# A change to a kernel

A Trainium2 kernel in Tile for eight cores. Each change is traced through the code before it is run; then its result is given, and at the end why.

## The inputs

From the reference program:

~~~python
D_MODEL = 2048
BATCH = 1
SEQ = 256
DEPTH = 2
N_MIXERS = 2
GLA_HEADS = 4
GLA_DK = D_MODEL // 2
GLA_DV = D_MODEL
GLA_DK_HEAD = GLA_DK // GLA_HEADS
GLA_DV_HEAD = GLA_DV // GLA_HEADS
GLA_RANK = 16
GLA_TAU = 16.0
GLA_CHUNK = 64
FOX_HEADS = 16
FOX_HEAD_DIM = D_MODEL // FOX_HEADS
FOX_Q_BLOCK = 128
D_FF = 5632
CONV_WIDTH = 3
NORM_EPS = 1e-6
MOD_SCALE = 0.1
kernel_name = "hybrid_gla_fox_convffn_adaln"
_drawn_inputs = setup_float32
def setup_float32(seed: int = 0) -> dict:
    key = jax.random.key(0)
    ks = jax.random.split(key, 24)
    n_gla = (DEPTH + 1) // 2
    n_fox = DEPTH // 2
    f32 = jnp.float32
    def w(k, shape, fan_in, scale=1.0):
        return (scale * fan_in ** -0.5) * jax.random.normal(k, shape, f32)
    def gain(k, shape):
        return 1.0 + 0.05 * jax.random.normal(k, shape, f32)
    gla_in = 2 * GLA_DK + 2 * GLA_DV + GLA_RANK
    fox_in = 4 * D_MODEL + FOX_HEADS
    return {
        "x": jax.random.normal(ks[0], (BATCH, SEQ, D_MODEL), f32),
        "c": jax.random.normal(ks[1], (BATCH, D_MODEL), f32),
        "w_mod": w(ks[2], (DEPTH, D_MODEL, 6 * D_MODEL), D_MODEL, MOD_SCALE),
        "b_mod": 0.02 * jax.random.normal(ks[3], (DEPTH, 6 * D_MODEL), f32),
        "norm_mix": gain(ks[4], (DEPTH, D_MODEL)),
        "norm_ffn": gain(ks[5], (DEPTH, D_MODEL)),
        "gla_w_in": w(ks[6], (n_gla, D_MODEL, gla_in), D_MODEL),
        "gla_w_gate": w(ks[7], (n_gla, GLA_RANK, GLA_DK), GLA_RANK),
        "gla_b_gate": 0.1 * jax.random.normal(ks[8], (n_gla, GLA_DK), f32),
        "gla_norm": gain(ks[9], (n_gla, GLA_DV)),
        "gla_w_out": w(ks[10], (n_gla, GLA_DV, D_MODEL), GLA_DV),
        "fox_w_in": w(ks[11], (n_fox, D_MODEL, fox_in), D_MODEL),
        "fox_b_f": 3.0 + 0.5 * jax.random.normal(ks[12], (n_fox, FOX_HEADS), f32),
        "fox_q_norm": gain(ks[13], (n_fox, FOX_HEAD_DIM)),
        "fox_k_norm": gain(ks[14], (n_fox, FOX_HEAD_DIM)),
        "fox_w_out": w(ks[15], (n_fox, D_MODEL, D_MODEL), D_MODEL),
        "ffn_w_up": w(ks[16], (DEPTH, D_MODEL, 2 * D_FF), D_MODEL),
        "ffn_conv_w": w(ks[17], (DEPTH, CONV_WIDTH, 2 * D_FF), CONV_WIDTH),
        "ffn_conv_b": 0.02 * jax.random.normal(ks[18], (DEPTH, 2 * D_FF), f32),
        "ffn_w_down": w(ks[19], (DEPTH, D_FF, D_MODEL), D_FF),
        "norm_final": gain(ks[20], (D_MODEL,)),
    }
def setup_float32(seed=0):
    import zlib
    import numpy as np
    out = dict(_drawn_inputs(seed))
    spreads = {}
    factors = {'fox_q_norm': 8.0, 'fox_k_norm': 8.0, 'ffn_conv_b': 3.043}
    for name, (base, spread) in spreads.items():
        noise = np.random.default_rng([zlib.crc32(name.encode()), seed]).standard_normal(out[name].shape)
        drawn = base * np.exp(spread * noise) if base else spread * noise
        out[name] = __import__('jax').numpy.asarray(drawn.astype(out[name].dtype))
    for name, factor in factors.items():
        out[name] = (out[name] * factor).astype(out[name].dtype)
    return out
def setup_inputs():
    return {k: jnp.asarray(v).astype(jnp.bfloat16) for k, v in setup_float32(0).items()}
~~~

## The kernel

This version passes the check below. Parts that the changes do not touch are left out, as marked.

~~~python
import numpy as np
import ml_dtypes
from concourse import mybir, bass
F32 = mybir.dt.float32
BF = mybir.dt.bfloat16
AF = mybir.ActivationFunctionType
OP = mybir.AluOpType
ALL8 = ("core_a", "core_b", "hbm")
HEAD4 = ("core_a", "core_b")
EPS = 1e-6
GROUPS = [list(range(8))]
T = 128
def input_shard_spec():
    return {
        "x": (None, None, ALL8),
        "norm_mix": (None, ALL8),
        "norm_ffn": (None, ALL8),
        "norm_final": (ALL8,),
        "gla_norm": (None, ALL8),
        "gla_w_gate": (None, None, HEAD4),
        "gla_b_gate": (None, HEAD4),
        "gla_w_out": (None, ALL8, None),
        "fox_w_out": (None, ALL8, None),
        "fox_b_f": (None, ALL8),
        "ffn_w_down": (None, ALL8, None),
    }
KINDS = "th" + "t" + "rth" * 2 + "rth" + "rt" + "r"
ORDER = "010101010101010101010101010101"
class PS:
    def __init__(self, tile, bank):
        self.tile, self.bank = tile, bank
    def __getitem__(self, k):
        return self.tile[k]
class Thread:
    def __init__(self, gen, prio):
        self.gen, self.prio, self.cond, self.fin = gen, prio, lambda: 0, 0.0
class Clocked:
    def __init__(self, k, eng, fixed, per):
        self._k, self._e, self._fixed, self._per, self.free, self._last = k, eng, fixed, per, 0.0, None
    def __getattr__(self, name):
        f = getattr(self._e, name)
        if name in ("dma_start", "partition_id", "preload_act_table_set"):
            return f
        def call(out, *a, **kw):
            n = int(np.prod(out.shape[1:]))
            th, k = self._k.cur, self._k
            dep = th.fin if k.last_eng is not self else 0.0
            start = max(self.free, k.t, dep)
            self.free = start + self._fixed + self._per * n + (150 if "scale" in kw and not isinstance(kw["scale"], float) else 0)
            th.fin = max(th.fin, self.free + 120)
            k.last_eng = self
            return f(out, *a, **kw)
        return call
class Proxy:
    def __init__(self, nc, vector, scalar):
        self._nc, self.vector, self.scalar = nc, vector, scalar
    def __getattr__(self, name):
        return getattr(self._nc, name)
class K:
    NB = 8
    WINDOW = 3
    NS = {"w4": 15, "up": 8, "dnr": 1, "wa": 1}
    def __init__(self, tc, ins, outs):
        nc = tc.nc
        self.cur, self.last_eng = Thread(None, 0), None
        self.dve, self.act_e = Clocked(self, nc.vector, 110, 1.04), Clocked(self, nc.scalar, 110, 0.83)
        self.tc, self.nc, self.ins, self.out = tc, Proxy(nc, self.dve, self.act_e), ins, outs[0]
        self.wd = []
        self.t = 0.0
        self.ev = {}
        self.free_banks = list(range(self.NB))
        self.pool_free, self.dma_free = 0.0, 2400.0
        self.W, self.slot, self.cnt = {}, {}, {}
        self.left, self.fins, self.used = {}, {}, {}
    def drive(self, threads):
        while threads:
            best, nxt = None, None
            for th in threads:
                w = th.cond()
                if w is None:
                    continue
                if w <= self.t:
                    if best is None or th.prio < best.prio:
                        best = th
                elif nxt is None or w < nxt:
                    nxt = w
            if best is None:
                if nxt is None:
                    raise RuntimeError("no thread can run")
                self.t = nxt
                continue
            self.cur, self.last_eng = best, None
            try:
                r = next(best.gen)
            except StopIteration:
                threads.remove(best)
                continue
            best.cond = lambda: 0
            if not isinstance(r, tuple):
                self.t += r
                best.fin = self.t + 120
            elif r[0] == "lat":
                best.cond = lambda w=self.t + r[1]: w
            elif r[0] == "fin":
                best.cond = lambda w=best.fin: w
            elif r[0] == "spawn":
                th = Thread(r[1], r[2])
                th.fin = best.fin
                threads.append(th)
            elif r[0] == "until":
                best.cond = lambda w=r[1]: w
            elif r[0] == "ev":
                best.cond = lambda n=r[1]: self.ev.get(n)
            elif r[0] == "pr":
                best.prio = r[1]
            elif r[0] == "bank":
                best.cond = lambda n=r[1]: 0 if len(self.free_banks) >= n else None
    def set(self, name, lat=0):
        self.ev[name] = self.t + lat
    def set_fin(self, name):
        self.ev[name] = self.cur.fin
    def room(self, *engs):
        while max(e.free for e in engs) > self.t + 200:
            yield ("until", max(e.free for e in engs) - 200)
    def ps(self, shape, dtype, name, keep=0):
        yield ("bank", 1 + keep)
        b = self.free_banks.pop(0)
        t = self.pp.tile(shape, dtype, tag=f"ps{b}", name=name, bufs=1)
        t_ = PS(t, b)
        return t_
    def rel(self, *tiles):
        for t in tiles:
            self.free_banks.append(t.bank)
    def wload(self, out, in_):
        if out.shape[0] == 128 and len(out.shape) == 3 and out.shape[1] == 8:
            for j in (0, 4):
                self.wload1(out[:, j:j + 4], in_[:, j:j + 4])
        elif len(out.shape) == 2 and out.shape[1] == 2048:
            for j in (0, 1024):
                self.wload1(out[:, j:j + 1024], in_[:, j:j + 1024])
        else:
            self.wload1(out, in_)
    def wload1(self, out, in_):
        d = self.nc.sync.dma_start(out=out, in_=in_)
        if len(self.wd) >= self.WINDOW:
            self.tc.add_manual_dep(
                d.ins, self.wd[-self.WINDOW].ins.name,
                mybir.DependencyInfo(mybir.DependencyClass.Sync, mybir.DependencyReason.DATA),
                reason="stream window")
        self.wd.append(d)
        return d
    def loader(self):
        for key, tag, shape, src in self.loads():
            i = self.cnt.get(tag, 0)
            self.cnt[tag] = i + 1
            n = self.NS[tag]
            if i >= n:
                yield ("ev", f"free:{tag}:{i - n}")
            if tag == "dnr":
                t, dst = self.dnr, self.dnr[0:64, :]
            elif tag == "wa":
                t = self.wa
                dst = t[:, :, 0:16] if i == 0 else t[:, :, 0:2]
            else:
                t = self.wp.tile(shape, BF, tag=f"{tag}{i % n}", name=key, bufs=1)
                dst = t[:]
            if tag == "up":
                dst = t[:].rearrange("p k (g c) -> p k g c", g=2)
                for j in range(2):
                    self.wload(dst[:, j], src(j))
            else:
                self.wload(dst, src)
            self.W[key], self.slot[key] = t, f"free:{tag}:{i}"
            size = 2 * 128 * int(np.prod(shape[1:]))
            self.dma_free = max(self.dma_free, self.t + 1400) + size / 330
            self.ev["w:" + key] = self.dma_free + 1500
            for _ in range(2):
                if self.late_fns and key[0] in "io":
                    self.late_fns.pop(0)()
                    if not self.late_fns:
                        self.ev["late"] = self.dma_free + 2000
            yield ("lat", 0)
    def wfree(self, *keys, users=2):
        for k in keys:
            n = self.used[k] = self.used.get(k, 0) + 1
            if n == users:
                self.ev[self.slot[k]] = self.t
    def loads(self):
        ins, pid, hid = self.ins, self.pid, self.hid
        def mod(l, i):
            src = ins["w_mod"][l, :, bass.ds(pid * 256 + 2048 * i, 256)].rearrange("(p k) c -> p k c", k=16)
            for h in range(2):
                yield f"m{l}{i}{h}", "w4", [128, 8, 256], src[:, 8 * h:8 * h + 8, :]
        def cols(w, col, name):
            src = w[:, bass.ds(col, 256)].rearrange("(k p) c -> p k c", p=128)
            for h in range(2):
                yield f"{name}{h}", "w4", [128, 8, 256], src[:, 8 * h:8 * h + 8, :]
        def out(w, name):
            for k in range(2):
                yield f"{name}{k}", "w4", [128, 2048], w[128 * k:128 * k + 128, :]
        for l in range(2):
            yield from mod(l, 0)
            yield from mod(l, 1)
            if l == 0:
                wi = ins["gla_w_in"][0]
                yield "wa0", "wa", [128, 16, 16], wi[:, 6144:6160].rearrange("(k p) c -> p k c", p=128)
                base = [hid * 256, hid * 256 + 1024, pid * 256 + 2048, pid * 256 + 4096]
            else:
                wi = ins["fox_w_in"][0]
                yield "wa1", "wa", [128, 16, 2], wi[:, bass.ds(pid * 2 + 8192, 2)].rearrange("(k p) c -> p k c", p=128)
                base = [pid * 256 + 2048 * i for i in range(4)]
            for i in (3, 2, 0, 1):
                yield from cols(wi, base[i], f"i{l}{i}")
# ... lines 214 to 226 left out
    def setup(self, cp, pp):
        nc, ins = self.nc, self.ins
        pid = nc.sync.partition_id()
        self.pid = pid
# ... lines 231 to 241 left out
        cb = cp.tile([128, 640], BF, name="cb")
        q.dma_start(out=cb[:], in_=nc.inline_tensor(cst, name="cst_bf")[:, :])
        ct = cp.tile([128, 16], BF, name="ct")
        q.dma_start(out=ct[:], in_=ins["c"][0, :].rearrange("(p k) -> p k", p=128))
        xt = self.apool.tile([128, 2, 256], BF, tag="Sb00", name="xt", bufs=1)
        q.dma_start(out=xt[:], in_=ins["x"][0].rearrange("(h p) d -> p h d", p=128))
        R = 14
        rows = cp.tile([R, 256], BF, name="rows")
        q.dma_start(out=rows[0:2, :], in_=ins["norm_mix"][:, :])
        apid = nc.scalar.partition_id()
        q.dma_start(out=rows[2:14, :],
                    in_=ins["b_mod"].rearrange("l (i d) -> (l i) d", i=6)[:, bass.ds(apid * 256, 256)])
        tb = np.zeros((8, 128), np.float32)
        for r in range(8):
            for p in range(8):
                tb[r, p] = float(p // 2 == r // 2)
        tbl = nc.inline_tensor(tb, name="cst_sel")
        nc.scalar.preload_act_table_set("natural_log_exp_and_others")
        self.ident, self.neg, self.bd = cb[:, 0:128], cb[:, 128:256], cb[:, 256:384]
        self.selh = [cb[:, 384:512], cb[:, 512:640]]
        self.onesb = cp.tile([128, 128], BF, name="onesb")
        nc.vector.memset(self.onesb[:], 1.0)
        self.onesf = cp.tile([128, 128], F32, name="onesf")
        nc.vector.memset(self.onesf[:], 1.0)
        self.epst = cp.tile([128, 1], F32, name="epst")
        nc.vector.memset(self.epst[:], EPS)
        e = cp.tile([128, 16], F32, name="ce")
        nc.scalar.activation(e[:], ct[:], AF.Exp, scale=-1.0)
        self.cond = cp.tile([128, 16], BF, name="cond")
        self.sig_tail(e[:])
        self.xs = [cp.tile([128, 2, T], F32, name=f"xs{i}") for i in range(2)]
        for h in range(2):
            pt = pp.tile([128, 2, T], BF, tag=f"ps{h}", name="ptx", bufs=1)
            for b in range(2):
                nc.tensor.transpose(pt[:, b, :], xt[:, h, 128 * b:128 * b + 128], self.ident)
            nc.vector.tensor_copy(self.xs[h][:], pt[:])
        nc.vector.tensor_tensor(self.cond[:], ct[:], e[:], OP.mult)
        cols = cp.tile([128, 2, R], F32, name="cols")
        pt = pp.tile([128, 2, R], BF, tag="ps2", name="ptc", bufs=1)
        for b in range(2):
            nc.tensor.transpose(pt[:, b, :], rows[:, 128 * b:128 * b + 128], self.ident[0:R, 0:R])
        nc.vector.tensor_copy(cols[:], pt[:])
        self.cols0 = cols
        cols1 = cp.tile([128, 2, R], F32, name="cols1")
        nc.vector.tensor_scalar(cols1[:], cols[:], 1.0, None, OP.add)
        self.cols1 = cols1
        late = cp.tile([8, 256], BF, name="late")
        nc.vector.memset(late[:], 0.0)
        q = nc.sync
        selc = cp.tile([128, 1], F32, name="selc")
        d = lambda o, i: lambda: q.dma_start(out=o, in_=i)
        fns = [
            d(late[0:1, :], ins["gla_b_gate"][:, :]),
            d(late[1:2, :], ins["gla_norm"][:, :]),
            lambda: q.dma_start(out=self.wg[0:16, :], in_=ins["gla_w_gate"][0]),
            lambda: q.dma_start(out=selc[:], in_=tbl[bass.ds(pid, 1), :].rearrange("o p -> p o")),
            d(late[2:4, :], ins["norm_ffn"][:, :]),
            d(late[4:5, :], ins["norm_final"][:].rearrange("(o d) -> o d", o=1)),
            d(late[5:6, 0:128], ins["fox_q_norm"][:, :]),
            d(late[6:7, 0:128], ins["fox_k_norm"][:, :]),
            d(late[7:8, 0:2], ins["fox_b_f"][:, :]),
        ]
        crow = []
        for l in range(2):
            cr = self.apool.tile([4, 1408], BF, tag=f"ysend{l}", name=f"cr{l}", bufs=1)
            fns.append(lambda cr=cr, l=l: q.dma_start(
                out=cr[0:3, :].rearrange("w (g c) -> w g c", g=2),
                in_=ins["ffn_conv_w"][l].rearrange("w (g c) -> w g c", g=2)[:, :, bass.ds(pid * 704, 704)]))
            fns.append(lambda cr=cr, l=l: q.dma_start(
                out=cr[3:4, :].rearrange("w (g c) -> w g c", g=2),
                in_=ins["ffn_conv_b"][l:l + 1].rearrange("w (g c) -> w g c", g=2)[:, :, bass.ds(pid * 704, 704)]))
            crow.append(cr)
        self.late, self.late_fns = (selc, late, crow), fns
        self.srow = [cp.tile([128, T], F32, name=f"srow{i}") for i in range(2)]
        for r_ in self.srow:
            nc.gpsimd.memset(r_[:], 0.0)
        self.nsr = 0
        self.wa = cp.tile([128, 16, 128], BF, name="wa")
        nc.gpsimd.memset(self.wa[:], 0.0)
        self.wg = cp.tile([128, 256], BF, name="wg")
        nc.gpsimd.memset(self.wg[:], 0.0)
        self.act = [cp.tile([128, 6, T], BF, name=f"act{i}") for i in range(2)]
        for a in self.act:
            nc.gpsimd.memset(a[:, 5, :], 0.0)
        self.dnr = cp.tile([128, 2048], BF, name="dnr")
        nc.gpsimd.memset(self.dnr[:], 0.0)
        self.ncum = [cp.tile([128, 256], BF, name=f"ncum{i}") for i in range(2)]
        for a in self.ncum:
            nc.gpsimd.memset(a[:], 0.0)
    def late_setup(self):
        nc, cp = self.nc, self.cp
        yield ("ev", "late")
        selc, late, crow = self.late
        self.scanm = cp.tile([128, 256], F32, name="scanm")
        nc.vector.memset(self.scanm[:], 1.0)
        for i in range(4):
            nc.vector.memset(self.scanm[:, 64 * i:64 * i + 1], 0.0)
        self.self_ = cp.tile([128, 128], F32, name="self_")
        nc.vector.tensor_scalar(self.self_[:], self.onesf[:], selc[:, 0:1], None, OP.mult)
        cols = cp.tile([128, 2, 8], F32, name="cols_late")
        pt = yield from self.ps([128, 2, 8], BF, "ptl")
        for b in range(2):
            nc.tensor.transpose(pt[:, b, :], late[:, 128 * b:128 * b + 128], self.ident[0:8, 0:8])
        nc.vector.tensor_copy(cols[:], pt[:])
        self.rel(pt)
        self.cols = cols
        qg = cp.tile([128, 1], F32, name="qg")
        nc.vector.tensor_scalar(qg[:], cols[:, 0, 5:6], 128 ** -0.5, None, OP.mult)
        self.qg = qg
        self.cols_bf = cols[:, 0, 7:8]
        self.cw = []
        for l in range(2):
            cm = cp.tile([4, 2, 64], BF, name=f"cm{l}")
            nc.vector.tensor_copy(cm[:], self.mixed(crow[l][:]))
            pt = yield from self.ps([128, 11, 4], BF, "ptw")
            for blk in range(11):
                src = self.blkcols(crow[l][:], blk) if blk < 10 else cm[:].rearrange("p g c -> p (g c)")
                nc.tensor.transpose(pt[:, blk, :], src, self.ident[0:4, 0:4])
            w = cp.tile([128, 11, 4], F32, name=f"cw{l}")
            nc.vector.tensor_copy(w[:], pt[:])
            self.rel(pt)
            self.cw.append(w)
        self.set("late2")
    @staticmethod
    def blkcols(ap, blk):
        if blk < 5:
            return ap[:, 128 * blk:128 * blk + 128]
        if blk < 10:
            o = 704 + 128 * (blk - 5)
            return ap[:, o:o + 128]
        return None
    def sig_tail(self, e):
        self.nc.scalar.activation(e, e, AF.Ln, bias=1.0)
        self.nc.scalar.activation(e, e, AF.Exp, scale=-1.0)
    @staticmethod
    def mixed(ap):
        return ap.rearrange("p (g c) -> p g c", g=2)[:, :, 640:704]
    def open_next(self):
        if self.nopen == len(ORDER):
            return
        X = int(ORDER[self.nopen])
        kind = self.kinds[X].pop(0)
        self.nopen += 1
        dst = {"t": self.srow[X][0:8, :], "r": self.recv[X][:], "h": self.h[X][:].rearrange("p s b t -> p s (b t)")}[kind]
        cm = self.tc.collective(replica_groups=GROUPS, shared_outs=[dst], sems=1)
        self.opened = X, kind, dst, cm, cm.__enter__()
    def coll(self, X, kind, src, **kw):
        while self.opened[0] != X:
            yield ("ev", f"coll{self.nopen}")
        _, k, dst, cm, cc = self.opened
        assert k == kind, (k, kind)
        (recv,) = cc.sems
        inc = cc.remote_dma_broadcast_einops(dst, src, remote_sem=recv, **kw)
        cc.wait_inc(recv, inc, acquire=[dst])
        cm.__exit__(None, None, None)
        size = 50 if kind == "t" else 1500
        t = max(self.t, self.pool_free + 750) + 400
        t = t + max(0, min(self.dma_free - t, 2000)) + size
        self.dma_free = max(self.dma_free, self.t) + size
        self.pool_free = t + 450
        self.cur.fin = self.pool_free
        self.set(f"coll{self.nopen}")
        self.open_next()
        yield ("until", self.cur.fin)
    def mods(self):
        nc = self.nc
        for l in range(2):
            for i, kind in enumerate(("sh", "scm", "g", "sh", "scf", "g")):
                p = None
                keys = [f"m{l}{i}{h}" for h in range(2)]
                if (l, i) == (0, 2):
                    yield ("ev", "late2")
                yield ("ev", "w:" + keys[1])
                p = yield from self.ps([128, 2], F32, "pmod", 1)
                for b in range(2):
                    for k in range(16):
                        nc.tensor.matmul(p[:, b:b + 1], self.W[keys[k // 8]][:, k % 8, 128 * b:128 * b + 128],
                                         self.cond[:, k:k + 1], start=k == 0, stop=k == 15)
                yield 950
                self.wfree(*keys, users=1)
                r = self.cp.tile([128, 2], F32, name=f"mod{l}{i}")
                base = (self.cols0 if kind == "sh" else self.cols1)[:, :, 2 + 6 * l + i]
                nc.vector.tensor_tensor(r[:], p[:], base, OP.add)
                if kind.startswith("sc"):
                    gain = self.cols0[:, :, l] if kind == "scm" else self.cols[:, :, 2 + l]
                    r2 = self.cp.tile([128, 2], F32, name=f"modg{l}{i}")
                    nc.vector.tensor_tensor(r2[:], r[:], gain, OP.mult)
                    r = r2
                self.rel(p)
                self.mod[l, i] = r
                self.set_fin(f"mod{l}{i}")
    def rstd(self, X, sq, selm, n):
# ... lines 434 to 439 left out
        row = ap.tile([1, T], F32, tag=f"row{X}", name="row", bufs=1)
# ... lines 441 to 449 left out
        rs = ap.tile([128, T], F32, tag=f"rs{X}", name="rs", bufs=1)
# ... lines 451 to 455 left out
    def norm(self, X):
        nc, ap = self.nc, self.apool
        xs = self.xs[X]
        sq = ap.tile([128, 2, T], BF, tag=f"sq{X}", name="sq", bufs=1)
        nc.vector.tensor_tensor(sq[:], xs[:], xs[:], OP.mult)
        yield ("fin",)
        rs = yield from self.rstd(X, sq, self.onesf, 2048)
        xn = ap.tile([128, 2, T], F32, tag=f"xn{X}", name="xn", bufs=1)
        nc.vector.tensor_tensor(xn[:], xs[:], rs[:].unsqueeze(1).to_broadcast([128, 2, T]), OP.mult)
        return xn
    def norm_ag(self, X, l, i):
# ... lines 467 to 474 left out
        pay = ap.tile([128, 2, T + 2], BF, tag=f"pay{X}", name="pay", bufs=1)
# ... lines 476 to 502 left out
    def proj_out(self, X, lhs, rhs, nk, wkeys):
        nc = self.nc
        ys = self.apool.tile([128, 16, T], BF, tag=f"ysend{X}", name="ysend", bufs=1)
        yield ("pr", 2)
        for k in wkeys:
            yield ("ev", "w:" + k)
        for g in range(4):
            ps = yield from self.ps([128, 4, T], F32, "pout", 1)
            for j in range(4):
                m = 4 * g + j
                for k in range(nk):
                    nc.tensor.matmul(ps[:, j, :], lhs(k, m), rhs(k), start=k == 0, stop=k == nk - 1)
            yield 4 * nk * 68
            if g % 2:
                nc.scalar.copy(ys[:, 4 * g:4 * g + 4, :], ps[:])
            else:
                nc.vector.tensor_copy(ys[:, 4 * g:4 * g + 4, :], ps[:])
            self.rel(ps)
        self.wfree(*wkeys)
        yield ("pr", 1)
        yield ("fin",)
        return ys
    def inproj(self, X, l, h):
        nc = self.nc
        yield ("pr", 10 + 4 * l + X)
        mv = lambda k: h[:, k // 2, k % 2, 2:]
        w = lambda i, k: self.W[f"i{l}{i}{k // 8}"][:, k % 8, :]
        done = lambda i: self.wfree(f"i{l}{i}0", f"i{l}{i}1")
        pa = yield from self.ps([128, T], F32, "pa", 2)
        yield ("ev", f"w:wa{l}")
        for k in range(16):
            nc.tensor.matmul(pa[:], self.W[f"wa{l}"][:, k, :], mv(k), start=k == 0, stop=k == 15)
        yield 1090
        self.wfree(f"wa{l}")
        self.set(f"pa{l}{X}", 100)
        yield ("ev", f"w:i{l}31")
        pra = yield from self.ps([128, 2, T], F32, "pra", 2)
        for b in range(2):
            for k in range(16):
                nc.tensor.matmul(pra[:, b, :], w(3, k)[:, 128 * b:128 * b + 128], mv(k), start=k == 0, stop=k == 15)
            yield 1090
        done(3)
        yield ("ev", f"w:i{l}21")
        pv = yield from self.ps([128, 256], F32, "pv", 2)
        for hh in range(2):
            for k in range(8 * hh, 8 * hh + 8):
                nc.tensor.matmul(pv[:], mv(k), w(2, k), start=k == 0, stop=k == 15)
            yield 1070
        done(2)
        if l == 0:
            v = self.apool.tile([128, 256], BF, tag=f"v{X}", name="v", bufs=1)
        else:
            v = self.vx[X]
        nc.scalar.copy(v[:], pv[:])
        self.rel(pv)
        pqk = yield from self.ps([128, 4, T], F32, "pqk", 2)
        for i in range(4):
            if i % 2 == 0:
                yield ("ev", f"w:i{l}{i // 2}1")
            for k in range(16):
                nc.tensor.matmul(pqk[:, i, :], w(i // 2, k)[:, 128 * (i % 2):128 * (i % 2) + 128], mv(k),
                                 start=k == 0, stop=k == 15)
            yield 1090
            if i % 2:
                done(i // 2)
        yield ("pr", 1)
        return pqk, pra, pa, v
    def gla(self, X, l, h):
        nc, ap = self.nc, self.apool
        yield ("ev", "late2")
        pqk, pra, pa, v = yield from self.inproj(X, l, h)
        if X == 1:
            yield ("ev", f"mix{l}0")
        aT = ap.tile([128, T], BF, tag="aT", name="aT", bufs=1)
        nc.scalar.copy(aT[:], pa[:])
        self.rel(pa)
        f2 = lambda n: ap.tile([128, 2, T], F32, tag="f" + n, name=n, bufs=1)
        fl = lambda t: t[:].rearrange("p b t -> p (b t)")
        er = f2("er")
        nc.scalar.activation(er[:], pra[:, 0:2, :], AF.Exp, scale=-1.0)
        yield ("fin",)
        pz = yield from self.ps([128, 2, T], F32, "pz")
        for b in range(2):
            nc.tensor.matmul(pz[:, b, :], self.wg[:, 128 * b:128 * b + 128], aT[:], start=True, stop=True)
        yield 200
        yield ("fin",)
# ... lines 589 to 599 left out
        nc.vector.tensor_tensor(ls[:], mn[:], ab[:], OP.subtract)
        nc.vector.tensor_tensor_scan(fl(cs), self.scanm[:], fl(ls), 0.0, OP.mult, OP.add)
        c4 = cs[:].rearrange("p b (n c) -> p (b n) c", c=64)
        eb, enb, ed = f2("eb"), f2("enb"), f2("ed")
# ... lines 604 to 609 left out
        dec = ap.tile([128, 4, 1], F32, tag="dec", name="dec", bufs=1)
        nc.scalar.activation(dec[:], c4[:, :, 63:64], AF.Exp, scale=1.0 / 16)
        b2 = lambda n: ap.tile([128, 2, T], BF, tag="b" + n, name=n, bufs=1)
# ... lines 613 to 627 left out
        am = ap.tile([128, T], BF, tag="am", name="am", bufs=1)
        kT = ap.tile([128, 256], BF, tag="kT", name="kT", bufs=1)
# ... lines 630 to 636 left out
        for n in range(2):
# ... lines 638 to 644 left out
            S = ap.tile([128, 2, 256], F32, tag=f"S{n}", name="S", bufs=1)
            if X == 0 and n == 0:
                nc.vector.tensor_copy(S[:], pkv[:])
            else:
                for kb in range(2):
                    nc.vector.scalar_tensor_tensor(S[:, kb, :], self.S[:, kb, :], dec[:, 2 * kb + n, :], pkv[:, kb, :],
                                                   OP.mult, OP.add)
            self.rel(pkv)
            self.S = S
            sb = ap.tile([128, 2, 256], BF, tag=f"Sb{X}{n}", name="Sb", bufs=1)
# ... lines 655 to 660 left out
        for d in range(2):
            last = [(n, kb) for n in range(2) if n in Sb for kb in range(2)]
            nc.tensor.matmul(po[:, d, :], v[:, 128 * d:128 * d + 128], am[:], start=True, stop=False)
            for i, (n, kb) in enumerate(last):
                nc.tensor.matmul(po[:, d, 64 * n:64 * n + 64], Sb[n][:, kb, 128 * d:128 * d + 128],
                                 qd[:, kb, 64 * n:64 * n + 64], start=False, stop=i == len(last) - 1)
        yield 500
        yield ("fin",)
        sq = ap.tile([128, 2, T], BF, tag=f"sq{X}", name="sqo", bufs=1)
        nc.scalar.activation(sq[:], po[:], AF.Square)
        o1 = er
        for d in range(2):
            nc.vector.scalar_tensor_tensor(o1[:, d, :], po[:, d, :], self.cols[:, d, 1:2], sr[:, d, :], OP.mult, OP.mult)
        self.rel(po)
        yield ("fin",)
        rs = yield from self.rstd(X, sq, self.self_, 512)
        og = b2(f"og{X}")
        nc.vector.tensor_tensor(og[:], o1[:], rs[:].unsqueeze(1).to_broadcast([128, 2, T]), OP.mult)
        self.set(f"mix{l}{X}")
        yield ("fin",)
        wo = lambda k, m: self.W[f"o{l}{k}"][:, 128 * m:128 * m + 128]
        return (yield from self.proj_out(X, wo, lambda k: og[:, k, :], 2, [f"o{l}0", f"o{l}1"]))
    def fox(self, X, l, h):
        nc, ap = self.nc, self.apool
        yield ("ev", "late2")
        pqk, pra, pa, v = yield from self.inproj(X, l, h)
        if X == 1:
            yield ("ev", f"mix{l}0")
        share = {"sqk": "fab", "qh": "fmn", "ql": "fcs", "rsk": "S0", "qk": "S1"}
        b4 = lambda n: ap.tile([128, 4, T], BF, tag=share[n], name=n, bufs=1)
        f4 = lambda n: ap.tile([128, 4, T], F32, tag=share[n], name=n, bufs=1)
        f1 = lambda n: ap.tile([2, T], F32, tag="f" + n, name=n, bufs=1)
        ab, mn, cum = f1("lab"), f1("lmn"), f1(f"fcum{X}")
        bfc = self.cols_bf[0:2]
        sq = b4("sqk")
        nc.scalar.activation(sq[:], pqk[:], AF.Square)
        nc.scalar.activation(ab[:], pa[0:2, :], AF.Abs, bias=bfc)
        nc.vector.tensor_scalar(mn[:], pa[0:2, :], bfc, 0.0, OP.add, OP.min)
        nc.scalar.activation(ab[:], ab[:], AF.Exp, scale=-1.0)
        nc.scalar.activation(ab[:], ab[:], AF.Ln, bias=1.0)
        self.rel(pa)
        yield ("fin",)
        pss = yield from self.ps([128, 4, T], F32, "pss")
# ... lines 704 to 707 left out
        nc.vector.tensor_tensor(mn[:], ab[:], mn[:], OP.subtract)
        init = 0.0 if X == 0 else self.cum[:, T - 1:T]
        nc.vector.tensor_tensor_scan(cum[:], self.onesf[0:2, :], mn[:], init, OP.mult, OP.add)
        self.cum = cum
        ks = slice(T * X, T * X + T)
# ... lines 713 to 732 left out
        S = T * (X + 1)
# ... lines 734 to 744 left out
        er = ap.tile([128, 2, T], F32, tag="fer", name="eg", bufs=1)
        nc.scalar.activation(er[:], pra[:, 0:2, :], AF.Exp, scale=-1.0)
        self.rel(pra)
        nm = ap.tile([128, 2], F32, tag="nm", name="nm", bufs=1)
        nc.vector.tensor_reduce(nm[:], pl[:, :, 0:S], mybir.AxisListType.X, OP.max, negate=True)
        yield ("fin",)
        p = ap.tile([128, 2, 256], F32, tag="S0", name="p", bufs=1)
        sm = ap.tile([128, 2], F32, tag="sm", name="sm", bufs=1)
# ... lines 753 to 756 left out
        rc = ap.tile([128, 2], F32, tag="rc", name="rc", bufs=1)
        nc.vector.reciprocal(rc[:], sm[:])
        pn = ap.tile([128, 2, 256], BF, tag="feb", name="pn", bufs=1)
        for hd in range(2):
            nc.vector.tensor_scalar(pn[:, hd, 0:S], p[:, hd, 0:S], rc[:, hd:hd + 1], None, OP.mult)
        self.sig_tail(er[:])
        yield ("fin",)
# ... lines 764 to 769 left out
        pT = ap.tile([128, 2, 2, T], BF, tag="fenb", name="pT", bufs=1)
# ... lines 771 to 780 left out
        og = ap.tile([128, 2, T], BF, tag=f"bog{X}", name="ogf", bufs=1)
        nc.vector.tensor_tensor(og[:], po[:], er[:], OP.mult)
        self.rel(po)
        self.set(f"mix{l}{X}")
        yield ("fin",)
        wo = lambda k, m: self.W[f"o{l}{k}"][:, 128 * m:128 * m + 128]
        return (yield from self.proj_out(X, wo, lambda k: og[:, k, :], 2, [f"o{l}0", f"o{l}1"]))
    def conv(self, X, l, g, blks, ps, G, V):
        nc, ap, cw, act = self.nc, self.apool, self.cw[l], self.act[X]
        def silu(b0, b1, pa=slice(0, 128)):
            g_ = G[pa, b0:b1, :]
            E = ap.tile([128, 3, T], F32, tag="E", name="E", bufs=2)
            e = E[pa, 0:b1 - b0, :]
            nc.scalar.activation(e, g_, AF.Exp, scale=-1.0)
            self.sig_tail(e)
            yield ("fin",)
            nc.vector.tensor_tensor(g_, g_, e, OP.mult)
        def mul(b0, b1, pa=slice(0, 128)):
            nc.vector.tensor_tensor(act[pa, b0:b1, :], V[pa, b0:b1, :], G[pa, b0:b1, :], OP.mult)
        if g:
            yield ("ev", f"conv{l}{X}{g - 1}")
        u = ap.tile([128, 3, T + 2], F32, tag="u", name="u", bufs=2)
        nc.scalar.copy(u[:, 0:len(blks)], ps[:, 0:len(blks)])
        ts = []
        for j, blk in enumerate(blks):
            t = ap.tile([128, T], F32, tag="t", name="t", bufs=3)
            nc.scalar.activation(t[:], ps[:, j, 2:], AF.Identity, scale=cw[:, blk, 2:3], bias=cw[:, blk, 3:4])
            ts.append(t)
        self.rel(ps)
        for j, blk in enumerate(blks):
            c = lambda i: cw[:, blk, i:i + 1]
            t = ts[j]
            yield from self.room(self.dve)
            nc.vector.scalar_tensor_tensor(t[:], u[:, j, 1:T + 1], c(1), t[:], OP.mult, OP.add)
            if blk < 10:
                dst = G[:, blk, :] if blk < 5 else V[:, blk - 5, :]
                nc.vector.scalar_tensor_tensor(dst, u[:, j, 0:T], c(0), t[:], OP.mult, OP.add)
            else:
                nc.vector.scalar_tensor_tensor(G[0:64, 5, :], u[0:64, j, 0:T], cw[0:64, blk, 0:1], t[0:64, :],
                                               OP.mult, OP.add)
                nc.vector.scalar_tensor_tensor(V[0:64, 5, :], u[64:128, j, 0:T], cw[64:128, blk, 0:1],
                                               t[64:128, :], OP.mult, OP.add)
        self.set(f"conv{l}{X}{g}")
        yield ("fin",)
        lo = slice(0, 64)
        if g == 0:
            yield from silu(0, 3)
        elif g == 1:
            yield from silu(3, 5)
        elif g == 2:
            yield from silu(5, 6, lo)
            mul(5, 6, lo)
            mul(0, 3)
        else:
            mul(3, 5)
        left = self.left[l, X] = self.left.get((l, X), 4) - 1
        self.fins[l, X] = max(self.fins.get((l, X), 0), self.cur.fin)
        if not left:
            self.ev[f"act{l}{X}"] = self.fins[l, X]
    def ffn(self, X, l, h):
        nc, ap = self.nc, self.apool
        cw = self.cw[l]
        yield ("pr", 12 + 4 * l + X)
        G = ap.tile([128, 6, T], BF, tag=f"G{X}", name="G", bufs=1)
        V = ap.tile([128, 6, T], BF, tag=f"V{X}", name="V", bufs=1)
        act = self.act[X]
        order = [0, 1, 2, 3, 4, 5, 10, 6, 7, 8, 9]
        up = lambda k: self.W[f"u{l}{k // 2}"][:, k % 2, :]
        for g in range(4):
            blks = order[3 * g:3 * g + 3]
            ps = yield from self.ps([128, 3, T + 2], F32, "pup", 2)
            for j, blk in enumerate(blks):
                for k in range(16):
                    if g == 0 and j == 0 and k % 2 == 0:
                        if k and k % 4 == 0:
                            yield 280
                        yield ("ev", f"w:u{l}{k // 2}")
                    lhs = self.blkcols(up(k), blk) if blk < 10 else self.um[:, k, :]
                    nc.tensor.matmul(ps[:, j, :], lhs, h[:, k // 2, k % 2, :], start=k == 0, stop=k == 15)
                yield 1110 if (g, j) != (0, 0) else 280
# ... lines 861 to 876 left out
    def final(self, X):
        nc, ap = self.nc, self.apool
        xn = yield from self.norm(X)
        y = ap.tile([128, 2, T], BF, tag=f"sq{X}", name="yf", bufs=1)
# ... lines 881 to 887 left out
        yt = ap.tile([128, 256], BF, tag=f"v{X}", name="yt", bufs=1)
# ... lines 889 to 894 left out
    def half(self, X):
        yield ("pr", 1)
        yield ("until", 4200)
        h = yield from self.norm_ag(X, 0, 0)
        for l in range(2):
            ys = yield from (self.gla if l == 0 else self.fox)(X, l, h)
            yield from self.rs_update(X, ys, l, 2)
            h = yield from self.norm_ag(X, l, 3)
# ... lines 903 to 907 left out
    def run(self):
        tc, nc, ins = self.tc, self.nc, self.ins
        with tc.sbuf_pool(name="cp", bufs=1) as cp, tc.sbuf_pool(name="wp", bufs=1) as wp, \
                tc.sbuf_pool(name="hp", bufs=1) as hp, tc.sbuf_pool(name="ap", bufs=1) as apool, \
                tc.psum_pool(name="pp", bufs=1) as pp, tc.manual_schedule():
            self.cp, self.wp, self.hp, self.apool, self.pp = cp, wp, hp, apool, pp
            self.mod = {}
            self.setup(cp, pp)
            self.recv = [apool.tile([128, 8, 2 * T], BF, name=f"recv{X}") for X in range(2)]
            self.h = [hp.tile([128, 8, 2, T + 2], BF, name=f"h{X}") for X in range(2)]
            self.kinds, self.nopen = [list(KINDS), list(KINDS)], 0
            self.open_next()
            self.kx = [cp.tile([128, 2, 256], BF, name=f"kx{i}") for i in range(2)]
            self.vx = [cp.tile([128, 256], BF, name=f"vx{i}") for i in range(2)]
            self.um = cp.tile([128, 16, 128], BF, name="um")
            self.drive([Thread(self.loader(), 0), Thread(self.late_setup(), 1.2), Thread(self.half(0), 1), Thread(self.half(1), 1),
                        Thread(self.mods(), 1.5)])
def kernel(tc, ins, outs):
    K(tc, ins, outs).run()
~~~

## The check

Each version is built for the chip and then run in the instruction-level simulator with its race detector on. The run must end, and the outputs must be finite and agree with the reference within bounds. A version can fail by a data race, a semaphore race, a deadlock, NaN or inf, wrong values, a read of memory that it has not written, or a refusal by the build. The simulator fills memory that was never written with NaN and refuses most reads of bytes that still belong to an earlier tile. Tile gives a tile its slot at its first write; tiles of one tag take their slots in the order in which the code first writes them, while other ready work may be reordered; a deadlock over slots is found when the kernel is built. The race detector takes semaphore waits and drains, with what follows from them, as order. Queue order serves between TensorE's matmuls and transposes, except in the row-tile case below; on another engine it does not order a compute instruction's write after an earlier compute instruction's read, whatever the distance. It also counts as data races, when nothing orders them, two engines on one PSUM bank and 32-partition quadrant, reads included; two matmuls from different row tiles of one tiling mode into one bank and quadrant; and two Pool instructions in which different Q7 cores both read or both write the same 16 partitions, the cores being counted from each operand's start partition. A wait on an engine's compute instruction covers its earlier compute instructions. Most reads of SBUF or PSUM bytes last written under another tensor's name are refused, padding included.

## Change 1, to the kernel above

~~~diff
--- before.py
+++ after.py
@@ -25,7 +25,7 @@
         "ffn_w_down": (None, ALL8, None),
     }
 KINDS = "th" + "t" + "rth" * 2 + "rth" + "rt" + "r"
-ORDER = "010101010101010101010101010101"
+ORDER = "010100010111000111000111000111"
 class PS:
     def __init__(self, tile, bank):
         self.tile, self.bank = tile, bank
@@ -71,7 +71,7 @@
         self.free_banks = list(range(self.NB))
         self.pool_free, self.dma_free = 0.0, 2400.0
         self.W, self.slot, self.cnt = {}, {}, {}
-        self.left, self.fins, self.used = {}, {}, {}
+        self.left, self.fins, self.used, self.held = {}, {}, {}, {}
     def drive(self, threads):
         while threads:
             best, nxt = None, None
@@ -101,6 +101,8 @@
                 best.fin = self.t + 120
             elif r[0] == "lat":
                 best.cond = lambda w=self.t + r[1]: w
+            elif r[0] == "cond":
+                best.cond = r[1]
             elif r[0] == "fin":
                 best.cond = lambda w=best.fin: w
             elif r[0] == "spawn":
@@ -119,6 +121,10 @@
         self.ev[name] = self.t + lat
     def set_fin(self, name):
         self.ev[name] = self.cur.fin
+    def acquire(self, name, n):
+        while self.held.get(name, 0) >= n:
+            yield ("cond", lambda: 0 if self.held.get(name, 0) < n else None)
+        self.held[name] = self.held.get(name, 0) + 1
     def room(self, *engs):
         while max(e.free for e in engs) > self.t + 200:
             yield ("until", max(e.free for e in engs) - 200)
@@ -174,7 +180,7 @@
             size = 2 * 128 * int(np.prod(shape[1:]))
             self.dma_free = max(self.dma_free, self.t + 1400) + size / 330
             self.ev["w:" + key] = self.dma_free + 1500
-            for _ in range(2):
+            for _ in range(1):
                 if self.late_fns and key[0] in "io":
                     self.late_fns.pop(0)()
                     if not self.late_fns:
@@ -285,22 +291,22 @@
         cols1 = cp.tile([128, 2, R], F32, name="cols1")
         nc.vector.tensor_scalar(cols1[:], cols[:], 1.0, None, OP.add)
         self.cols1 = cols1
+        self.wg = cp.tile([128, 256], BF, name="wg")
+        nc.gpsimd.memset(self.wg[:], 0.0)
         late = cp.tile([8, 256], BF, name="late")
         nc.vector.memset(late[:], 0.0)
         q = nc.sync
         selc = cp.tile([128, 1], F32, name="selc")
         d = lambda o, i: lambda: q.dma_start(out=o, in_=i)
-        fns = [
-            d(late[0:1, :], ins["gla_b_gate"][:, :]),
-            d(late[1:2, :], ins["gla_norm"][:, :]),
-            lambda: q.dma_start(out=self.wg[0:16, :], in_=ins["gla_w_gate"][0]),
-            lambda: q.dma_start(out=selc[:], in_=tbl[bass.ds(pid, 1), :].rearrange("o p -> p o")),
-            d(late[2:4, :], ins["norm_ffn"][:, :]),
-            d(late[4:5, :], ins["norm_final"][:].rearrange("(o d) -> o d", o=1)),
-            d(late[5:6, 0:128], ins["fox_q_norm"][:, :]),
-            d(late[6:7, 0:128], ins["fox_k_norm"][:, :]),
-            d(late[7:8, 0:2], ins["fox_b_f"][:, :]),
-        ]
+        fns = [lambda: q.dma_start(out=selc[:], in_=tbl[bass.ds(pid, 1), :].rearrange("o p -> p o"))]
+        nc.scalar.dma_start(out=late[0:1, :], in_=ins["gla_b_gate"][:, :])
+        nc.scalar.dma_start(out=self.wg[0:16, :], in_=ins["gla_w_gate"][0])
+        nc.scalar.dma_start(out=late[1:2, :], in_=ins["gla_norm"][:, :])
+        nc.scalar.dma_start(out=late[2:4, :], in_=ins["norm_ffn"][:, :])
+        nc.scalar.dma_start(out=late[4:5, :], in_=ins["norm_final"][:].rearrange("(o d) -> o d", o=1))
+        nc.scalar.dma_start(out=late[5:6, 0:128], in_=ins["fox_q_norm"][:, :])
+        nc.scalar.dma_start(out=late[6:7, 0:128], in_=ins["fox_k_norm"][:, :])
+        nc.scalar.dma_start(out=late[7:8, 0:2], in_=ins["fox_b_f"][:, :])
         crow = []
         for l in range(2):
             cr = self.apool.tile([4, 1408], BF, tag=f"ysend{l}", name=f"cr{l}", bufs=1)
@@ -318,8 +324,6 @@
         self.nsr = 0
         self.wa = cp.tile([128, 16, 128], BF, name="wa")
         nc.gpsimd.memset(self.wa[:], 0.0)
-        self.wg = cp.tile([128, 256], BF, name="wg")
-        nc.gpsimd.memset(self.wg[:], 0.0)
         self.act = [cp.tile([128, 6, T], BF, name=f"act{i}") for i in range(2)]
         for a in self.act:
             nc.gpsimd.memset(a[:, 5, :], 0.0)
@@ -330,14 +334,12 @@
             nc.gpsimd.memset(a[:], 0.0)
     def late_setup(self):
         nc, cp = self.nc, self.cp
-        yield ("ev", "late")
+        yield ("until", 12500)
         selc, late, crow = self.late
         self.scanm = cp.tile([128, 256], F32, name="scanm")
         nc.vector.memset(self.scanm[:], 1.0)
         for i in range(4):
             nc.vector.memset(self.scanm[:, 64 * i:64 * i + 1], 0.0)
-        self.self_ = cp.tile([128, 128], F32, name="self_")
-        nc.vector.tensor_scalar(self.self_[:], self.onesf[:], selc[:, 0:1], None, OP.mult)
         cols = cp.tile([128, 2, 8], F32, name="cols_late")
         pt = yield from self.ps([128, 2, 8], BF, "ptl")
         for b in range(2):
@@ -349,6 +351,10 @@
         nc.vector.tensor_scalar(qg[:], cols[:, 0, 5:6], 128 ** -0.5, None, OP.mult)
         self.qg = qg
         self.cols_bf = cols[:, 0, 7:8]
+        self.set("late1")
+        yield ("ev", "late")
+        self.self_ = cp.tile([128, 128], F32, name="self_")
+        nc.vector.tensor_scalar(self.self_[:], self.onesf[:], selc[:, 0:1], None, OP.mult)
         self.cw = []
         for l in range(2):
             cm = cp.tile([4, 2, 64], BF, name=f"cm{l}")
@@ -376,16 +382,20 @@
     @staticmethod
     def mixed(ap):
         return ap.rearrange("p (g c) -> p g c", g=2)[:, :, 640:704]
-    def open_next(self):
-        if self.nopen == len(ORDER):
-            return
-        X = int(ORDER[self.nopen])
+    def open_next(self, X=None):
+        if X is None:
+            if self.nopen >= len(ORDER):
+                return
+            X = int(ORDER[self.nopen])
+        self.log.append(X)
         kind = self.kinds[X].pop(0)
         self.nopen += 1
         dst = {"t": self.srow[X][0:8, :], "r": self.recv[X][:], "h": self.h[X][:].rearrange("p s b t -> p s (b t)")}[kind]
         cm = self.tc.collective(replica_groups=GROUPS, shared_outs=[dst], sems=1)
         self.opened = X, kind, dst, cm, cm.__enter__()
     def coll(self, X, kind, src, **kw):
+        if not ORDER:
+            self.open_next(X)
         while self.opened[0] != X:
             yield ("ev", f"coll{self.nopen}")
         _, k, dst, cm, cc = self.opened
@@ -410,7 +420,7 @@
                 p = None
                 keys = [f"m{l}{i}{h}" for h in range(2)]
                 if (l, i) == (0, 2):
-                    yield ("ev", "late2")
+                    yield ("ev", "late1")
                 yield ("ev", "w:" + keys[1])
                 p = yield from self.ps([128, 2], F32, "pmod", 1)
                 for b in range(2):
@@ -569,8 +579,8 @@
         return pqk, pra, pa, v
     def gla(self, X, l, h):
         nc, ap = self.nc, self.apool
+        pqk, pra, pa, v = yield from self.inproj(X, l, h)
         yield ("ev", "late2")
-        pqk, pra, pa, v = yield from self.inproj(X, l, h)
         if X == 1:
             yield ("ev", f"mix{l}0")
         aT = ap.tile([128, T], BF, tag="aT", name="aT", bufs=1)
@@ -682,8 +692,8 @@
         return (yield from self.proj_out(X, wo, lambda k: og[:, k, :], 2, [f"o{l}0", f"o{l}1"]))
     def fox(self, X, l, h):
         nc, ap = self.nc, self.apool
+        pqk, pra, pa, v = yield from self.inproj(X, l, h)
         yield ("ev", "late2")
-        pqk, pra, pa, v = yield from self.inproj(X, l, h)
         if X == 1:
             yield ("ev", f"mix{l}0")
         share = {"sqk": "fab", "qh": "fmn", "ql": "fcs", "rsk": "S0", "qk": "S1"}
@@ -789,16 +799,19 @@
         nc, ap, cw, act = self.nc, self.apool, self.cw[l], self.act[X]
         def silu(b0, b1, pa=slice(0, 128)):
             g_ = G[pa, b0:b1, :]
+            yield from self.acquire("E", 2)
             E = ap.tile([128, 3, T], F32, tag="E", name="E", bufs=2)
             e = E[pa, 0:b1 - b0, :]
             nc.scalar.activation(e, g_, AF.Exp, scale=-1.0)
             self.sig_tail(e)
             yield ("fin",)
             nc.vector.tensor_tensor(g_, g_, e, OP.mult)
+            self.held["E"] -= 1
         def mul(b0, b1, pa=slice(0, 128)):
             nc.vector.tensor_tensor(act[pa, b0:b1, :], V[pa, b0:b1, :], G[pa, b0:b1, :], OP.mult)
         if g:
             yield ("ev", f"conv{l}{X}{g - 1}")
+        yield from self.acquire("conv", 1)
         u = ap.tile([128, 3, T + 2], F32, tag="u", name="u", bufs=2)
         nc.scalar.copy(u[:, 0:len(blks)], ps[:, 0:len(blks)])
         ts = []
@@ -820,6 +833,7 @@
                                                OP.mult, OP.add)
                 nc.vector.scalar_tensor_tensor(V[0:64, 5, :], u[64:128, j, 0:T], cw[64:128, blk, 0:1],
                                                t[64:128, :], OP.mult, OP.add)
+        self.held["conv"] -= 1
         self.set(f"conv{l}{X}{g}")
         yield ("fin",)
         lo = slice(0, 64)
@@ -916,6 +930,7 @@
             self.recv = [apool.tile([128, 8, 2 * T], BF, name=f"recv{X}") for X in range(2)]
             self.h = [hp.tile([128, 8, 2, T + 2], BF, name=f"h{X}") for X in range(2)]
             self.kinds, self.nopen = [list(KINDS), list(KINDS)], 0
+            self.log = []
             self.open_next()
             self.kx = [cp.tile([128, 2, 256], BF, name=f"kx{i}") for i in range(2)]
             self.vx = [cp.tile([128, 256], BF, name=f"vx{i}") for i in range(2)]
~~~

### Trace

1. The hunks, in order.
- `ORDER` becomes `"010100010111000111000111000111"`; it fixes the collective order over `srow`, `recv` and `h`.
- `held`, a `"cond"` arm in `drive` and a counting `acquire` are added, in Python only.
- `loader` issues one late function per `i`/`o` load instead of two.
- `wg` and its Pool memset move earlier. Eight small loads (rows of `late`, `wg[0:16]`) go to the ScalarE queue at setup. `fns` keeps `selc` and four `crow` loads.
- `late_setup` starts at 12500, sets `late1` after `cols`, `qg` and `cols_bf`, then waits for `late` before `self_` and `cw`.
- `open_next` takes an optional X and appends to `log`; `coll` gets an `if not ORDER` arm.
- `mods` waits for `late1` at (0,2). `gla` and `fox` run `inproj` before waiting for `late2`.
- `conv` holds "conv" (1) over `u`/`t` (tags `u`, `t`); `silu` holds "E" (2).
- `self.log = []` is set before the first `open_next`.

2. Does the order string fit? Its pieces are 0101, 0001, 0111, then 000111 three times: 4+4+4+18 = 30. The zeros are 2+3+1+9 = 15, and so are the ones. `KINDS` is t h t r t h r t h r t h r t r, 15 letters. Positions: 0:t0, 1:t1, 2:h0, 3:h1, 4:t0, 5:r0, 6:t0, 7:t1, 8:h0, 9:r1, 10:t1, 11:h1, 12-14: r,t,h of 0, 15-17: r,t,h of 1, 18-20 of 0, 21-23 of 1, 24-26: r,t,r of 0, 27-29: r,t,r of 1. Each thread pops its own kinds in order, so `assert k == kind` meets the same sequence as before. After position 29, `nopen` is 30 and `open_next` returns.

3. Can a thread miss its turn? `coll` waits on `coll{nopen}` while `opened[0] != X`. The holder does `self.set(f"coll{self.nopen}")` and then `self.open_next()`, so a waiter wakes, rereads `opened`, and waits on the new number if it is still not its turn. First trip: half 1 finds position 1 open. After position 4, half 1 can wait only on coll6 and coll7, then meets position 7. No wake-up is lost.

4. Can the order block itself? Positions 4 to 6 need half 0 to finish gla, `proj_out` and the next norm without half 1. Only half 1 waits for `mix{l}0`; no printed wait of half 0 needs half 1, apart from weight slots. Half 1 has passed position 3 by then, and its `inproj` needs no collective, so the `i0` weights get their second user. `o0` is released by half 1's `proj_out` between positions 7 and 9, which half 0 does not hold up. At 12 to 14 half 0 runs ahead, and half 1's ffn at 15 needs weights that half 0 has already used. Slots tied to two users are thus released by a thread free to run. The rest of `loads` is left out, so the exact ring positions cannot be formed.

5. Does an early opening expose a destination that still has unemitted readers? Opening at k+1 follows the send at k.
- `h[0]` at 8: its readers are the `inproj` matmuls, emitted before t0 at 4. At 14: the ffn matmuls of half 0 precede r0 at 12.
- `h[1]` at 11: its readers came before t1 at 7.
- `srow[0]` at 6: opened after r0 at 5, whose payload derives from the row received at 4. At 13 and 25 the t also follows an r of the same half.
- `recv[0]` at 26: opened after t0 at 25, which needs the `xs` that position 24 updated. `recv[1]` at 29 likewise.
So the readers precede each opening as far as the printed lines show. `rstd`, `norm_ag` and `rs_update` are partly left out; `self.nsr` has no printed use besides its zero.

6. Do halves collide on tags without X? In gla these include `aT`, `f…`, `S0`, `S1`, `am`, `kT`. Half 1 still waits `yield ("ev", f"mix{l}0")` before `aT`, now after `late2`. Half 0 reaches fox (same tags) only after 14, beyond r1 at 9, by which time half 1's gla has been emitted. `inproj` writes only PSUM banks and `v{X}` or `vx[X]`, and half 1's scan state is read after `mix`. No shared tag is opened early.

7. Does `inproj` read anything that `late2` used to cover? It uses `W`, `h` and PSUM. `wa` is cleared in setup and loaded under `w:wa0`. `wg`, `scanm`, `cols`, `self_` and `cw` are read later, behind `late2`. `mods` at (0,2) and after needs `self.cols` at i = 4, set before `late1`; `cols0` and `cols1` come from setup. Every name exists before its use.

8. Are the moved loads ordered? `late` has its VectorE memset emitted before its eight row loads, `wg` its Pool memset before `wg[0:16]`; both are tiles, so dependency tracking waits on those writes. The transposes of `late` are emitted later and read rows written by memset or load. `Clocked.__getattr__` returns `dma_start` unwrapped, and ScalarE may issue plain DMAs without a cast. The Trainium skill's DMA page says two DMAs are not ordered by their queue, but these write separate rows.

9. Does `late` still fire? Five functions remain, one per `i` load; eight `i0` loads exist (four matrices, two halves). The fifth empties the list and sets `late`. Those loads are w4 numbers 4 to 8, below 15, so none waits for a slot. `self_` and `cw` follow that event, thus after `selc` and both `crow` writes were issued. `ysend{X}` takes over the `crow` slot only in `proj_out`, behind `late2`.

10. Banks: can waiting for `late2` with banks held starve `late_setup`? Each half holds `pa`, `pra`, `pqk`: 6 of 8. `late_setup` asks for one, `mods` for two free, and the latter gives its bank back after its own add. Half 1's last request with half 0 at three: two held, three free, and three required, so it is granted. In ffn, a waiting `conv` holds `ps`, but the holder of "conv" yields only in `room`, on time.

11. Can the new counters hang or leak? `acquire("conv", 1)` follows the wait on `conv{g-1}`, so no holder waits for an earlier group; the decrement precedes `set`. Inside it up to three `t` tiles with `bufs=3` and one `u` are used, and every access is emitted before release. So a next conv's `t` write follows the old readers. "E" allows two holders for two slots, and its decrement follows the last read, `tensor_tensor(g_, g_, e)`. With two waiters, `drive` re-evaluates `cond` after the first increments, and `acquire` loops anyway.

12. Weighing. The riskiest new access is a destination opened earlier relative to the other half, such as `recv[0]` at 26; t0 at 25, which depends on the consumed update, closes it. Next is the shared `t` tag, closed by `acquire("conv", 1)`. What remains open are the hidden lines of `rstd`, `norm_ag`, `rs_update` and `loads`. A failure there would most likely be a slot or collective deadlock. No printed line yields a fault, and a pass is the forecast.

Verdict before the run: it passes the check (chance of passing: 82 in 100).

### Result

The version passed the check.

## Why change 1 passed

A near version deadlocked:

~~~text
concourse.bass_interp.DeadlockException: Deadlock detected!
Tile i100_2064 (needed by I-2065, InstDMACopy from kernel.py::144) is waiting for a slot of tag 'w45' of pool 'wp' (bufs=1); all of that tag's slots are held by d00_694.
Tile t_1715 (needed by I-1716, InstActivation from kernel.py::52) is waiting for a slot of tag 't' (without tag= or offset=, a tile's tag is its name) of pool 'ap' (bufs=3); all of that tag's slots are held by t_1621, t_1623, t_1713.
If the tiles on a line above must be live at the same time, raise bufs= for their tag or give some of them another tag.
[cut]
~~~

From that version to this one:

~~~diff
--- before.py
+++ after.py
@@ -26,5 +26,5 @@
     }
 KINDS = "th" + "t" + "rth" * 2 + "rth" + "rt" + "r"
-ORDER = "010100010111010101001011010101"
+ORDER = "010100010111000111000111000111"
 class PS:
     def __init__(self, tile, bank):
@@ -72,5 +72,5 @@
         self.pool_free, self.dma_free = 0.0, 2400.0
         self.W, self.slot, self.cnt = {}, {}, {}
-        self.left, self.fins, self.used = {}, {}, {}
+        self.left, self.fins, self.used, self.held = {}, {}, {}, {}
     def drive(self, threads):
         while threads:
@@ -102,4 +102,6 @@
             elif r[0] == "lat":
                 best.cond = lambda w=self.t + r[1]: w
+            elif r[0] == "cond":
+                best.cond = r[1]
             elif r[0] == "fin":
                 best.cond = lambda w=best.fin: w
@@ -120,4 +122,8 @@
     def set_fin(self, name):
         self.ev[name] = self.cur.fin
+    def acquire(self, name, n):
+        while self.held.get(name, 0) >= n:
+            yield ("cond", lambda: 0 if self.held.get(name, 0) < n else None)
+        self.held[name] = self.held.get(name, 0) + 1
     def room(self, *engs):
         while max(e.free for e in engs) > self.t + 200:
@@ -794,4 +800,5 @@
         def silu(b0, b1, pa=slice(0, 128)):
             g_ = G[pa, b0:b1, :]
+            yield from self.acquire("E", 2)
             E = ap.tile([128, 3, T], F32, tag="E", name="E", bufs=2)
             e = E[pa, 0:b1 - b0, :]
@@ -800,8 +807,10 @@
             yield ("fin",)
             nc.vector.tensor_tensor(g_, g_, e, OP.mult)
+            self.held["E"] -= 1
         def mul(b0, b1, pa=slice(0, 128)):
             nc.vector.tensor_tensor(act[pa, b0:b1, :], V[pa, b0:b1, :], G[pa, b0:b1, :], OP.mult)
         if g:
             yield ("ev", f"conv{l}{X}{g - 1}")
+        yield from self.acquire("conv", 1)
         u = ap.tile([128, 3, T + 2], F32, tag="u", name="u", bufs=2)
         nc.scalar.copy(u[:, 0:len(blks)], ps[:, 0:len(blks)])
@@ -825,4 +834,5 @@
                 nc.vector.scalar_tensor_tensor(V[0:64, 5, :], u[64:128, j, 0:T], cw[64:128, blk, 0:1],
                                                t[64:128, :], OP.mult, OP.add)
+        self.held["conv"] -= 1
         self.set(f"conv{l}{X}{g}")
         yield ("fin",)
~~~

The place most easily broken is the `t` tag in `conv`. It has `bufs=3`, and each call writes up to three `t` tiles by `nc.scalar.activation(t[:], ...)` before reading them back in a loop that yields at `yield from self.room(self.dve)`.

In the near version another half's `conv` could start at that yield. Its `t` write then needs a slot whose last reader, a `scalar_tensor_tensor` of the suspended `conv`, is emitted later. The message fits: `t_1715` waits while `t_1621`, `t_1623` and `t_1713` hold all slots. Likely two came from the suspended call and one from the newcomer, a mix that needs two calls open at once.

Here `yield from self.acquire("conv", 1)` admits one call, and `self.held["conv"] -= 1` comes after the last reader of its tiles. "E" is bounded likewise by `acquire("E", 2)` against `bufs=2`.

The other line, `i100_2064` waiting for `w45` held by `d00_694`, is likely a consequence: weights stay held until the stalled ffn finishes. `ORDER` changed too, and no run separates it from the counter. The rule, from the message and the stated Tile behaviour: a slot is freed only after its tile's accesses, and a wait cycle is found at build.

On a chip. No chip run of this version is shown, and a pass in the simulator leaves that open.

The trace in hindsight. Step 11 decided it: one conv at a time, release after the last reader, three `t` slots for at most three blocks.

Step 10's bank counts hold. With half 0 at three and half 1 at two, three of eight are free; `ps(..., "pqk", 2)` requires 1 + 2 = 3 and is granted, after which both halves hold 6 of 8 while they wait for `late2`.

Step 8 is false in "its eight row loads": seven loads fill the eight rows of `late`, and the eighth ScalarE load is `wg[0:16]`; the ordering it concludes stands. Step 6's list of gla tags without X leaves out `dec`, `bqd`, `bki` and `bke`, which the same wait on `mix{l}0` covers.

Steps 4 and 5 rested partly on left-out lines of `loads`, `rstd`, `norm_ag` and `rs_update`. The pass settles their doubts about slots at the build, and those about collective order in the simulator only.

To carry over. When generator threads share a rotating tag, check whether a yield lies between a tile's write and its last read, and whether a counter released after that read keeps live tiles within `bufs`.
